# A change to a kernel

A Trainium2 kernel in raw Bass. Each change is traced through the code before it is run; then its result is given, and at the end why.

## The inputs

From the reference program:

~~~python
D_MODEL = 1024
BATCH = 1
SEQ = 512
DEPTH = 2
GRID_W = 64
CTX_LEN = 256
EPS = 1e-6
POOL_WINDOWS = (2, 4, 8, 16)
POOL_GROUPS = len(POOL_WINDOWS)
POOL_GROUP_DIM = D_MODEL // 8
POOL_WIDTH = POOL_GROUPS * POOL_GROUP_DIM
SGU_HEADS = 4
SGU_HEAD_DIM = D_MODEL // 8
SGU_WIDTH = SGU_HEADS * SGU_HEAD_DIM
CHUNK = 128
AB_IN = 2 * POOL_WIDTH + 3 * SGU_WIDTH
AB_MIX = POOL_WIDTH + SGU_WIDTH
FNET_HEADS = 4
FNET_HEAD_DIM = D_MODEL // 8
FNET_WIDTH = FNET_HEADS * FNET_HEAD_DIM
MLA_HEADS = 8
QK_NOPE = 64
QK_ROPE = 32
V_DIM = 64
Q_LORA = D_MODEL // 4
KV_LORA = D_MODEL // 8
MLA_WIDTH = MLA_HEADS * V_DIM
CD_IN = 2 * FNET_WIDTH + Q_LORA + KV_LORA + QK_ROPE + MLA_WIDTH
CD_MIX = FNET_WIDTH + MLA_WIDTH
ROPE_AXIS = QK_ROPE // 2
ROPE_BASE = 10000.0
Q_BLOCK = 128
ALPHA = (2 * DEPTH) ** 0.25
BETA = (8 * DEPTH) ** -0.25
N_EVEN = (DEPTH + 1) // 2
N_ODD = DEPTH // 2
CHUNK_2 = 64
HEAD_DIM = 64
N_HEADS_TOTAL = D_MODEL // HEAD_DIM
N_HEADS_B = N_HEADS_TOTAL // 4
def setup_inputs(seed=0):
    out = dict(first_inputs(seed))
    for name, value in second_inputs(seed + 1).items():
        if name != "x":
            out[name + "_2"] = value
    return out
def setup_inputs(seed=0):
    import zlib
    import numpy as np
    out = dict(_drawn_inputs(seed))
    spreads = {}
    factors = {'ctx': 8.0,
     'c_ctx': 5.279,
     'ab_b_mod': 8.0,
     'ab_pool_scale': 8.0,
     'ab_sgu_b': 8.0,
     'cd_b_mod': 8.0,
     'cd_q_norm': 8.0,
     'cd_kv_norm': 8.0,
     'cd_w_q_up': 6.632,
     'diff_lambda_k1_2': 8.0,
     'rel_bias_2': 2.681}
    for name, (base, spread) in spreads.items():
        noise = np.random.default_rng([zlib.crc32(name.encode()), seed]).standard_normal(out[name].shape)
        drawn = base * np.exp(spread * noise) if base else spread * noise
        out[name] = __import__('jax').numpy.asarray(drawn.astype(out[name].dtype))
    for name, factor in factors.items():
        out[name] = (out[name] * factor).astype(out[name].dtype)
    return out
~~~

## The kernel

This version passes the check below. Parts that the changes do not touch are left out, as marked.

~~~python
from contextlib import ExitStack
import math
import numpy as np
import concourse.bass as bass
from concourse import mybir
F32 = mybir.dt.float32
F32R = mybir.dt.float32r
ACT = mybir.ActivationFunctionType
ALU = mybir.AluOpType
AX = mybir.AxisListType
P = 128
D = 1024
KT = D // P
L = 512
LC = 256
LA = L + LC
NT = L // P
NC = LC // P
BANK = 512
# ... lines 20 to 23 left out
HALO = 8
# ... lines 25 to 30 left out
CW = 256
# ... lines 32 to 46 left out
CD_PIECES = {n: divmod(i, 4) for i, n in enumerate((4, 6, 7, 8, 10, 12, 14, 15, 21, 22, 23, 24, 26, 27, 28, 30))}
LATE_MOD = [("ab_w_mod", c0) for c0 in range(2 * D, 3 * D, CW)] + [("cd_w_mod", c0) for c0 in range(0, 3 * D, CW)]
# ... lines 49 to 51 left out
MOD_FIRST = (0, 4, 1, 5, 2, 6, 3, 7)
# ... lines 53 to 58 left out
for _i, _ch in enumerate((1, 2, 3, 4, 5, 8, 9)):
# ... lines 60 to 74 left out
    def mark(self, event):
        self.count += self.step
        self.values[event] = self.count
        return self.sem, self.step
# ... lines 79 to 87 left out
class Ring:
    def __init__(self, slots):
        self.slots, self.at = list(slots), 0
    def take(self):
        self.at += 1
        return self.slots[(self.at - 1) % len(self.slots)]
    def take_pair(self):
        if self.at % 2:
# ... lines 96 to 99 left out
def weight_plan():
# ... lines 101 to 104 left out
    for ch in (6, 0, 7, 1, 2, 3, 4, 5, 8, 9):
        add(("ab_in", ch), "ab_w_in", 0, "cols", ch * CW, CW, True)
    for c in range(4):
        add(("ab_out", c), "ab_w_out", 0, "rows", 256 * c, 2, True)
    for ch, (c0, n) in enumerate(CD_CHUNKS):
# ... lines 110 to 112 left out
    for c in range(4):
        add(("cd", c), "cd_w_out", 0, "rows", 256 * c, 2, True)
    for layer in range(DEPTH):
        for f in (1, 2):
            if f == 2:
                for c, (_, pieces) in enumerate(MIX_CHUNKS):
                    add(("mix_in", layer, c), "w_in_2", layer, "pieces", pieces, CW, True)
                for c in range(4):
                    add((("mix", layer), c), "w_out_2", layer, "rows", 256 * c, 2, True)
            for c in range(FF // CW):
                add(("gate", f, layer, c), f"ffn{f}_w_gate_2", layer, "cols", c * CW, CW, True)
                add(("up", f, layer, c), f"ffn{f}_w_up_2", layer, "cols", c * CW, CW, True)
            for c in (*range(FT // 2 - 3), FT // 2 - 2, FT // 2 - 1, FT // 2 - 3):
                add((("ffn", f, layer), c), f"ffn{f}_w_down_2", layer, "rows", 256 * c, 2, True)
    return plan, number
def mix_order():
# ... lines 129 to 131 left out
    def run(step, needs, *work):
        order.append(step)
        at = due(needs)
        for engine, us, event in work:
            free[engine] = at = max(free[engine], at) + us
            at += 0.15
            if event:
                made[event] = at
# ... lines 140 to 143 left out
    def step_of(stream):
# ... lines 145 to 163 left out
        if kind == "band_scores":
            return [("A", h // 2)] + [("at", i - 2)] * (i > 1), [("pe", 0.22 * n, None), ("dve", 2 * dve(n * P) + 0.1 * (n > 2), None),
                                                                ("act", act(n * P, 0.3), ("ae", i))]
        if kind == "band_turn":
            return [("ae", i)], [("pe", 0.112 * n, ("at", i)), ("act", act(n * P), ("ap", i))]
# ... lines 169 to 196 left out
    def dense():
        made[MIX_CHUNKS[0][0]], made[MIX_CHUNKS[1][0]], made["w", 2], made["w", 3] = -10.0, 2.0, 0.0, 4.0
        for c in range(2, len(MIX_CHUNKS)):
            name, j = MIX_CHUNKS[c][0]
            yield ("chunk", c), [], [("act", 1.95, None), ("dve", 2.35, ("w", c + 1))]
            if name == "V":
                for t in range(NT):
                    yield ("project_v", c, t), [("w", c)], [("pe", 2.9, None), ("act", act(CW), ("v", j, t))]
# ... lines 205 to 230 left out
    while product or any(heads) or any(streams):
        now = free["pe"]
        choices = [(due(h[1]), n, "source", n) for n, h in enumerate(heads) if h]
        choices += [(due(step_of(s)[0]), 10 + n, "stream", n) for n, s in enumerate(streams) if s]
# ... lines 235 to 251 left out
PLAN, CHUNK = weight_plan()
# ... lines 253 to 256 left out
def build(nc, A, out):
    ctx = ExitStack()
    names = [0]
    def sb(scope, name, shape, dt=F32):
        names[0] += 1
        return scope.enter_context(nc.sbuf_tensor(f"{name}_{names[0]}", shape, dt))
    with ctx:
        signals = []
        def signal(name, step=1):
            signals.append(Signal(ctx.enter_context(nc.semaphore(name)), step))
            return signals[-1]
# ... lines 268 to 273 stand in the diff
        pre_g_landed = signal("pre_g_landed", 16)
        count_landed, post_g_landed = signal("inv_count_landed", 16), signal("post_g_landed", 16)
        g_row_landed, b_row_landed = signal("g_row_landed", 16), signal("b_row_landed", 16)
        dft_d_landed, dft_l_landed, mla_landed = (signal(f"{n}_landed", 16) for n in ("dft_d", "dft_l", "mla"))
        band_landed, stick_landed = signal("band_bias_landed", 16), signal("stick_consts_landed", 16)
        lam_landed, dist_landed = signal("lambda_consts_landed", 16), signal("distances_landed", 16)
        stored = signal("stored", 16)
        psum_full = signal("psum_full")
        w_hi_made, silu_c_made, mod_row_made = signal("w_hi_made"), signal("silu_c_made"), signal("mod_row_made")
        scaled_act, h_hi_made, ab_kept = signal("scaled_by_act"), signal("h_hi_made"), signal("ab_kept")
        gb_silu, gate_row_made, normed = signal("gb_silu_made"), signal("gate_row_made"), signal("normed")
        cd_kept, squared, f_cs_made = signal("cd_kept"), signal("squared"), signal("f_cs_made")
        v_made, k_made, q_made, keys_shared = (signal(n) for n in ("v_made", "k_made", "q_made", "keys_shared"))
        exp_made, probs_turned = signal("exp_made"), signal("probs_turned_by_act")
        silu_made, ff_hi_made, mix_kept = signal("silu_made"), signal("ff_hi_made"), signal("mix_kept")
        lam_exp, stick_copied, stick_step = signal("lambda_exp_made"), signal("stick_copied"), signal("stick_step_act")
        attn_kept = signal("attention_kept_by_act")
        ln_put = signal("ln_put")
        swap_zeroed, slots_zeroed, q_turned = signal("rope_swap_zeroed"), signal("zero_rows_made"), signal("q_rope_put")
        mod_sum_made, silu_zeroed = signal("mod_sum_made"), signal("silu_zeroed")
        cols_made, mod_made, w_lo_made = signal("cols_made"), signal("mod_made"), signal("w_lo_made")
        scale_made, part_made, h_lo_made = signal("one_plus_scale_made"), signal("scaled_by_dve"), signal("h_lo_made")
        sgu_w_turned, diag_made, v_stats = signal("sgu_w_turned"), signal("gate_diag_made"), signal("v_stats_made")
        v_normed, u_gated_made, mixed = signal("v_normed"), signal("u_gated_made"), signal("mixed")
        biased, residual, kept_dve = signal("variance_biased"), signal("residual_step"), signal("latent_kept_by_dve")
        rope_step, maxed, turned_dve = signal("rope_step"), signal("row_max_made"), signal("probs_turned_by_dve")
        summed, gated, ff_lo_made = signal("reciprocal_made"), signal("up_gated"), signal("ff_lo_made")
        stick_dve = signal("stick_step_dve")
        attn_put, lam_made, weighed = signal("attention_put"), signal("lambda_made"), signal("maps_weighed")
        biased_in, ob_step = signal("scores_biased"), signal("subln_step")
        pool_biased = signal("mean_biased_by_pool")
        consts_set, zeroed, pooled = signal("consts_set"), signal("pool_in_zeroed"), signal("pooled")
        rsqrt_made, ln_made, masked, stick_cut = (signal(n) for n in ("rsqrt_made", "ln_made", "band_masked", "stick_masked"))
        bank_of, freed = {}, {}
        psum = ctx.enter_context(nc.psum_tensor("psum", [P, 8 * BANK], F32))
        def bank(b, n=BANK, off=0):
            return psum[:, b * BANK + off:b * BANK + off + n]
        def full(event, n=BANK, off=0):
            return bank(bank_of.get(event, 0), n, off)
        def rows(event, p0, p1, n=BANK, off=0):
            b = bank_of.get(event, 0)
            return psum[p0:p1, b * BANK + off:b * BANK + off + n]
        raw = [sb(ctx, "raw", [P, 2048]) for _ in range(2)]
# ... lines 317 to 328 left out
        work = [sb(ctx, "work", [P, BANK]) for _ in range(3)]
# ... lines 330 to 351 left out
        mod_row = [sb(first, "mod_row", [96, CW]) for _ in range(2)]
# ... lines 353 to 355 left out
        mod_w = [sb(mod_scope, "mod_w", [P, KT, CW]) for _ in range(8)]
# ... lines 357 to 360 left out
        late_sums = sb(sums_scope, "late_mod_w", [P, KT, CW])
# ... lines 362 to 366 left out
        v_norm = sb(ab, "v_norm", [P, 6, BANK])
# ... lines 368 to 370 left out
        late_w = [t[:, 0:3, :].rearrange("p a b -> p (a b)")[:, 0:KT * CW].rearrange("p (k n) -> p k n", n=CW) for t in (u_gated, silu_ga)]
# ... lines 372 to 455 left out
        def shape_of(c):
            _, _, kind, _, n, _ = PLAN[c]
            return (2, D) if kind == "rows" else (4 if kind == "fnet" else KT, n)
# ... lines 459 to 466 left out
        def weights(key):
            nk, n = shape_of(CHUNK[key])
            return [t[:, 0:nk * n].rearrange("p (k n) -> p k n", k=nk) for t in split_tiles(key)]
        def split_tiles(key):
            i = slot_of[key]
            if i < 2:
                return w_split[i]
            if key[0] == "ab_out":
                return ab_spare[i - 2]
            if key[0] == "cd":
                return cd_spare[i - 2]
            if key[0][0] == "mix":
                return mix_spare[i - 2]
            return [t[:, 4 * i - 8:4 * i - 4, :].rearrange("p k n -> p (k n)") for t in (ff_hi, ff_lo)]
# ... lines 481 to 487 left out
        def rows_of(hd):
            return slice(32 * ROPE_AT[hd % 4], 32 * ROPE_AT[hd % 4] + 32)
        def v_place(ch, t):
            return CW * (t % 2) if ch == 6 else 0
        def mod_turn_of(n):
            return MOD_FIRST.index(n) if n < 8 else n
# ... lines 494 to 504 left out
        work_number = {event: i for i, event in enumerate(work_order)}
# ... lines 506 to 526 left out
        def sync_program(sp):
            loaded = [0]
            def raws_to(end):
                while loaded[0] < min(end + 1, len(PLAN)):
                    c = loaded[0]
                    name, layer, kind, c0, n, _ = PLAN[c]
                    nk, width = shape_of(c)
                    if kind == "rows":
                        src = A[name][layer][c0:c0 + 2 * P, :]
                    elif kind == "pieces":
                        src = A[name][layer][:, c0[-1][0]:c0[-1][0] + c0[-1][1]]
                    else:
                        src = A[name][layer][:, c0:c0 + n]
                    dst = raw[c % 2][:, 0:nk * width].rearrange("p (k n) -> p k n", k=nk)
                    if c > 1:
                        before = key_of[c - 2]
                        if before[0] == "mod":
                            sp.wait_ge(*psum_full["modp", before[1]])
                        else:
                            sp.wait_ge(*w_lo_made[before])
                    if kind == "pieces" and len(c0) == 2:
                        first_piece = A[name][layer][:, c0[0][0]:c0[0][0] + P]
                        sp.dma_start(dst[:, :, 0:P], first_piece.rearrange("(k p) n -> p k n", p=P)).then_inc(*raw_landed[c % 2].mark(("first", c)))
                        dst = dst[:, :, P:CW]
                    sp.dma_start(dst, src.rearrange("(k p) n -> p k n", p=P)).then_inc(*raw_landed[c % 2].mark(c))
                    loaded[0] += 1
            def mod_chunk(w, c0):
                return A[w][0][:, c0:c0 + CW].rearrange("(k p) n -> p k n", p=P)
            for name, k in VECS:
                src = A[name]
                while len(src.shape) > 1:
                    src = src.rearrange("a b -> (a b)") if len(src.shape) == 2 else src.rearrange("a b c -> (a b c)")
                sp.dma_start(vec_rows[VOFF[name]:VOFF[name] + k, :], src.rearrange("(k p) -> k p", p=P)).then_inc(*vecs_landed.mark(name))
# ... lines 560 to 569 stand in the diff
                before = m - 1 if m > 12 else m - 3
                sp.wait_ge(*psum_full["modp", 8 + before if m > 2 else 7])
                w, c0 = LATE_MOD[m]
                sp.dma_start(late_w[s], mod_chunk(w, c0)).then_inc(*late_landed[s].mark(m))
            def inv_count(g):
                sp.wait_ge(*(pooled[g - 1] if g else psum_full["modp", 8 + 11]))
                sp.dma_start(inv_cnt[:, :], A["k_inv_count"][g].partition_broadcast(P)).then_inc(*count_landed.mark(g))
            raws_to(3)
            for m in range(3):
                late(m)
# ... lines 580 to 584 left out
            raws_to(4)
# ... lines 586 to 588 left out
            raws_to(5)
            for m in range(8, 12):
                late(m)
            raws_to(6)
            inv_count(0)
            late(12)
            raws_to(7)
# ... lines 596 to 598 left out
            raws_to(8)
# ... lines 600 to 602 left out
            raws_to(9)
            raws_to(CHUNK["ab_out", 0] + 2)
# ... lines 605 to 607 left out
            raws_to(CHUNK["cd_in", 0] + 5)
# ... lines 609 to 614 left out
            for i in range(4):
                if i == 2:
                    raws_to(CHUNK["cd_in", 0] + 6)
                at = rows_of(i)
                for k in range(2):
                    sp.dma_start(q_turn[:, k, :, ROPE_AT[i], :], q_heads[k][:, i::4, NOPE:QK]).then_inc(*mla_landed.mark("q_rope"))
                sp.dma_start(rope_c[at, :], A["k_rope_cos"][NOPE:QK, :]).then_inc(*mla_landed.mark("rope"))
                sp.dma_start(rope_s[at, :], A["k_rope_sin"][NOPE:QK, :]).then_inc(*mla_landed.mark("rope"))
                sp.dma_start(swap[at, at], A["k_rope_swap"][NOPE:QK, NOPE:QK]).then_inc(*mla_landed.mark("rope"))
            raws_to(CHUNK["cd_in", 0] + 6)
# ... lines 625 to 628 left out
            raws_to(CHUNK["cd", 0] + 5)
# ... lines 630 to 642 left out
            for layer in range(DEPTH):
                for s in (("ffn", 1, layer), ("mix", layer), ("ffn", 2, layer)):
                    begin = CHUNK["mix_in", layer, 0] if s[0] == "mix" else CHUNK["gate", s[1], layer, 0]
                    if s[0] == "ffn":
                        raws_to(begin + 4)
                        sp.wait_ge(*residual["scaled", before or "cd", NT - 1])
                        gains(s, layer)
                    if s[0] == "mix":
                        raws_to(begin + 3)
# ... lines 652 to 658 left out
                        raws_to(begin + 4)
                        sp.dma_start(sub_g[:, :], A["diff_subln_g_2"][layer].partition_broadcast(P)).then_inc(*lam_landed.mark(layer))
                        for i, name in enumerate(("q1", "k1", "q2", "k2")):
                            sp.dma_start(lam[:, i, :], A[f"diff_lambda_{name}_2"][layer].partition_broadcast(P)).then_inc(*lam_landed.mark(layer))
                        raws_to(CHUNK[s, 3])
# ... lines 664 to 666 left out
            raws_to(len(PLAN))
# ... lines 668 to 671 left out
        def tensor_program(pe):
# ... lines 673 to 688 left out
            def begin(key):
                pe.wait_ge(*w_lo_made[key])
                return weights(key)
            def end(key):
                psum_full.values["used", key] = psum_full.count
            def project(event, w, j, n, hi, lo, off, width, ring):
                b = claim(ring.take(), event)
                for k in range(KT):
                    m = mm3(psum[0:n, b * BANK:b * BANK + width], w[0][:, k, j:j + n], w[1][:, k, j:j + n],
                            tokens(hi, k, off, width), tokens(lo, k, off, width), k == 0, k == KT - 1)
                done(m, event)
            def project_tokens(event, w, n, hi, lo, t, ring):
                b = claim(ring.take(), event)
                for k in range(KT):
                    m = mm3(bank(b, n), tokens(hi, k, t * P, P), tokens(lo, k, t * P, P), w[0][:, k, :], w[1][:, k, :],
                            k == 0, k == KT - 1)
                done(m, event)
            def mod_product(n, w, b=None):
                event = ("modp", n)
                b = claim(rot.take() if b is None else b, event)
                for k in range(KT):
                    p0 = 32 * (k % 3)
                    m = mm(psum[p0:p0 + 32, b * BANK:b * BANK + CW], silu_c[:, k, :], w[:, k, :], k < 3, k > KT - 4)
# ... lines 712 to 721 left out
            def turn(kind, t, src, banks=None):
                for h in range(2):
                    b = claim(banks[h] if banks else rot.take(), (kind, t, h))
                    for k in range(4):
                        m = pe.transpose(bank(b, P, k * P), src[:, (4 * h + k) * P:(4 * h + k + 1) * P], ident[:, :])
# ... lines 727 to 740 left out
            def down_part(s, nk, hi, lo, c, i, off, ready, opens):
                w = weights((s, c))
                for h in range(2):
# ... lines 744 to 746 left out
                    for kk in range(2):
                        k = 2 * c + kk
                        ready(i, k, h)
                        m = mm3(bank(b), tokens(hi, k, off, P), tokens(lo, k, off, P), w[0][:, kk, h * BANK:(h + 1) * BANK],
                                w[1][:, kk, h * BANK:(h + 1) * BANK], opens and kk == 0, False)
                return m
            def down(s, nk, hi, lo, ready, follow):
                chunks = nk // 2
                last = [chunks - TAIL + c for c in range(TAIL)]
                for c in range(chunks - TAIL):
                    begin((s, c))
                    for i in range(NT):
                        m = down_part(s, nk, hi, lo, c, i, i * P, ready, c == 0)
                    done(m, ("chunk", s, c))
                    end((s, c))
                for i in range(NT):
                    order = last if i or chunks == TAIL else [last[0], last[2], last[3], last[1]]
                    for n, c in enumerate(order):
                        if i == 0:
                            pe.wait_ge(*w_lo_made[s, c])
                        m = down_part(s, nk, hi, lo, c, i, i * P, ready, chunks == TAIL and n == 0)
# ... lines 768 to 777 left out
                rot.at = 0
# ... lines 779 to 783 left out
                    b = claim(6 + j, ("xs", p, j))
                    for t in range(NT):
                        if p == 0:
                            pe.wait_ge(*x_landed[t]["all"])
                        m = pe.transpose(bank(b, P, t * P), X[:, t, (2 * p + j) * P:(2 * p + j + 1) * P], ident[:, :])
                    done(m, ("xs", p, j))
            def first_mods(p):
                for n in (p, p + 4):
                    pe.wait_ge(*mod_landed[n][n])
                    mod_product(n, mod_w[n], 4 + n // 4)
                for n in (p, p + 4):
# ... lines 795 to 801 stand in the diff
                        bank_of["v", 6, t] = t // 2
# ... lines 803 to 809 stand in the diff
                        claim(2 + j, event)
                    for k in (2 * p, 2 * p + 1):
                        m = mm3(full(event), w[0][:, k, j * P:(j + 1) * P], w[1][:, k, j * P:(j + 1) * P], main_hi[:, k, :], main_lo[:, k, :],
                                k == 0, k == KT - 1)
                    if p == 3:
                        done(m, event)
            pe.wait_ge(*silu_c_made["c_ctx"])
            features(0)
            first_mods(0)
            features(1)
# ... lines 820 to 830 left out
            rot.at = 0
# ... lines 832 to 841 left out
            for step in AB_STEPS:
# ... lines 843 to 846 left out
                elif kind == "v":
                    _, ch, t = step
                    w = begin(("ab_in", ch)) if t == 0 else weights(("ab_in", ch))
# ... lines 850 to 854 left out
                    for k in range(KT):
                        m = mm3(bank(b, CW, v_place(ch, t)), tokens(h_hi, k, t * P, P), tokens(h_lo, k, t * P, P), w[0][:, k, :], w[1][:, k, :],
# ... lines 857 to 869 left out
                elif kind == "group":
                    _, ch, j, r = step
                    w = begin(("ab_in", ch)) if j == r == 0 else weights(("ab_in", ch))
# ... lines 873 to 877 left out
                elif kind == "end":
                    end(("ab_in", step[1]))
# ... lines 880 to 894 left out
            def out_part(s, c, i, off):
                w = weights(("ab_out", c))
                for h in range(2):
# ... lines 898 to 900 left out
                    for kk in range(2):
# ... lines 902 to 904 left out
                        m = mm3(bank(b), tokens(h_hi, k, off, P), tokens(h_lo, k, off, P), w[0][:, kk, h * BANK:(h + 1) * BANK],
                                w[1][:, kk, h * BANK:(h + 1) * BANK], k == 0, k == KT - 1)
# ... lines 907 to 918 left out
            for c in range(2):
                begin(("ab_out", c))
# ... lines 921 to 931 left out
            for i in range(NT):
                for c in (2, 3):
                    if i == 0:
                        begin(("ab_out", c))
# ... lines 936 to 952 left out
            rot.at = 0
# ... lines 954 to 972 left out
            for ch in range(8):
                w = begin(("cd_in", ch))
# ... lines 975 to 991 left out
            def rope(event, src):
                b = claim(rot.take(), event)
                done(mm(bank(b), swap[:, :], src, True, True), event)
# ... lines 995 to 1024 left out
            def pair_keys(p):
                for r, (off, n) in enumerate(RANGES):
# ... lines 1027 to 1035 left out
            for c in range(2):
                w = begin(("fnet", c))
# ... lines 1038 to 1047 left out
            for n in range(len(seq) + 2):
                if n < len(seq):
# ... lines 1050 to 1060 left out
                    for r, (off, width) in enumerate(RANGES):
# ... lines 1062 to 1074 left out
                if 0 <= n - 2 < len(seq):
# ... lines 1076 to 1081 left out
                    for k in range(6):
                        for p0 in (0, 64):
                            m = mm(psum[p0:p0 + 64, b * BANK:b * BANK + 64], probsT[(n - 2) % 2][:, k * P + p0:k * P + p0 + 64],
# ... lines 1085 to 1104 left out
            def first_groups(s, groups, to):
                for half_ in range(2):
                    pe.wait_ge(*h_lo_made["rt", s, 2 * half_ + 1, 1])
                    for n, (event, key, j) in enumerate(groups):
                        w = begin(key) if half_ == 0 and j == 0 else weights(key)
# ... lines 1110 to 1115 left out
            def ffn(f, layer, before, more):
# ... lines 1117 to 1119 left out
                for c in range(1, FF // CW):
                    for kind in ("gate", "up"):
                        w = begin((kind, f, layer, c))
# ... lines 1123 to 1129 left out
            def mixing(layer, before):
                s = ("mix", layer)
                proj, soft, stick = Ring([0, 1]), Ring([2, 3, 4]), Ring([5, 6, 7])
                first_groups(before, [(("feature", s, piece[0]), ("mix_in", layer, c), j)
                                      for c in range(2) for j, piece in enumerate(MIX_CHUNKS[c][1])], s)
                chunk = [None]
                def attend(v, h, t, b, pt):
                    for k in range(t + 1):
                        for p0 in (0, 64):
                            m = mm(psum[p0:p0 + 64, b * BANK:b * BANK + 64], pt[:, k * P + p0:k * P + p0 + 64], v[:, k, h * 64:(h + 1) * 64],
                                   k == 0, k == t)
                    return m
                def turn_probs(event, src, t):
                    b = claim(soft.take(), event)
                    for k in range(t + 1):
                        m = pe.transpose(bank(b, P, k * P), src[:, k * P:(k + 1) * P], ident[:, :])
# ... lines 1146 to 1151 left out
                for step in MIX_ORDER:
                    kind = step[0]
                    if kind == "chunk":
# ... lines 1155 to 1157 left out
                        begin(chunk[0])
                    elif kind == "project":
                        _, c, j, half_ = step
                        event, w = ("feature", s, MIX_CHUNKS[c][1][j][0], 0), weights(chunk[0])
# ... lines 1162 to 1167 left out
                    elif kind == "project_v":
                        _, c, t = step
                        project_tokens(("value", s, c, t), weights(chunk[0]), CW, h_hi, h_lo, t, proj)
# ... lines 1171 to 1179 left out
                    elif kind == "band_turn":
                        _, i, h, t = step
                        pe.wait_ge(*exp_made["a", s, i])
                        turn_probs(("at", s, i), band_slot(i), t)
# ... lines 1184 to 1210 left out
                    elif kind == "stick_scores":
                        h = step[1]
                        p0 = 64 * (h % 2)
                        for part, (tiles, o) in enumerate((((0,), 0), ((1, 3), 512), ((2,), 1024))):
# ... lines 1215 to 1232 left out
                    elif kind == "stick_values":
# ... lines 1234 to 1237 left out
                        pe.wait_ge(*stick_step["weights", s, h])
                        for kt in range(NT):
                            m = mm(psum[p0:p0 + 64, b * BANK + kt * P:(b + 1) * BANK], v_c[:, kt, h * 64:(h + 1) * 64],
# ... lines 1241 to 1244 left out
                    elif kind == "assemble_turn":
                        t = step[1]
                        for part, (k0, k1) in enumerate(((0, 3), (3, 5))):
# ... lines 1248 to 1256 left out
                    elif kind == "out":
                        _, t, c = step
                        if c == 0:
                            soft.slots, soft.at = ([2, 3, 4, 5, 6, 7], [4, 5, 6, 7], [6, 7], [0, 1])[t], 0
                        if t == 0:
                            pe.wait_ge(*w_lo_made[s, c])
# ... lines 1263 to 1271 left out
                rot.at = 0
# ... lines 1273 to 1278 left out
        def scalar_program(act):
# ... lines 1280 to 1290 left out
            def split_hi(key):
                c = CHUNK[key]
                nk, n = shape_of(c)
                act.wait_ge(*raw_landed[c % 2][c])
# ... lines 1295 to 1298 left out
                act.activation(split_tiles(key)[0][:, 0:nk * n], raw[c % 2][:, 0:nk * n], ACT.Copy).then_inc(*w_hi_made.mark(key))
            def split_at(c):
                if c < len(PLAN) and PLAN[c][5]:
                    split_hi(key_of[c])
            def split_piece(c, i):
                key = ("cd", c)
                if i == 0:
                    act.wait_ge(*raw_landed[CHUNK[key] % 2][CHUNK[key]])
                    act.wait_ge(*psum_full["used", ("fnet", c)] if c < 2 else psum_full["queries", HEADS // 2 - 1])
                at = slice(i * BANK, (i + 1) * BANK)
                act.activation(split_tiles(key)[0][:, at], raw[CHUNK[key] % 2][:, at], ACT.Copy).then_inc(*w_hi_made.mark((key, i)))
            def copy(o, event, src, kept, name=None, func=ACT.Copy, **kw):
                act.wait_ge(*psum_full[event])
                act.activation(o, src, func, **kw).then_inc(*kept.mark(name or event))
# ... lines 1313 to 1318 left out
            def mod_copy(n):
                i = mod_turn_of(n)
                if i > 1:
                    act.wait_ge(*psum_full["modt", i - 2 if i > 9 else MOD_FIRST[i - 2]])
                event = ("modp", n)
                copy(mod_row[i % 2][:, :], event, rows(event, 0, 96, CW), mod_row_made, n)
            def turn(kind, t, hi, off, scale, shift):
# ... lines 1326 to 1335 left out
                act.activation(tokens(hi, slice(0, 4), off, P), wv, ACT.Copy).then_inc(*h_hi_made.mark(event))
# ... lines 1337 to 1339 left out
                act.activation(tokens(hi, slice(4, 8), off, P), wv, ACT.Copy).then_inc(*h_hi_made.mark(event))
            def split_hi_of(event, o, src, ready):
                act.wait_ge(*ready)
                act.activation(o, src, ACT.Copy).then_inc(*h_hi_made.mark(event))
            def gate_copy(event, s, h):
                copy(gate_rows[:, s, h * BANK:(h + 1) * BANK], event, full(event), gate_row_made)
# ... lines 1346 to 1355 left out
            def turn_hi(s, t):
                for h in range(2):
                    event = ("rt", s, t, h)
                    act.wait_ge(*psum_full[event])
                    act.activation(main_hi[:, 4 * h:4 * h + 4, t * P:(t + 1) * P], full(event).rearrange("p (k n) -> p k n", k=4),
                                   ACT.Copy).then_inc(*h_hi_made.mark(event))
            def residual_square(s, t):
# ... lines 1363 to 1366 left out
                act.activation(wide[0][:, :], psum[:, 2 * t * BANK:(2 * t + 2) * BANK], ACT.Square, scale=D ** -0.5,
# ... lines 1368 to 1388 left out
            def features(p):
                event, k = ("xs", p, 0), 2 * p
                w = work_tile(event)
                act.wait_ge(*work_free(event))
                act.wait_ge(*scale_made["ab", p])
                act.wait_ge(*psum_full[event])
                act.activation(w[:, :], full(event), ACT.Identity, scale=scale1[:, k, 0:1], bias=mod_ab[:, k, 0:1]).then_inc(*scaled_act.mark(event))
                freed[event] = scaled_act[event]
                act.wait_ge(*scaled_act[event])
                act.activation(main_hi[:, k, :], w[:, :], ACT.Copy).then_inc(*h_hi_made.mark(event))
                event = ("xs", p, 1)
# ... lines 1400 to 1412 stand in the diff
                if kind == "turn":
                    t = step[1]
                    turn("xt", t, h_hi, t * P, scale1[:, :, 1], mod_ab[:, 0:8, 1])
                elif kind == "split":
                    split_at(CHUNK["ab_in", step[1]])
                elif kind == "mod":
                    mod_copy(step[1])
                elif kind == "gate":
                    gate_copy(step, step[1], step[2])
                elif kind in ("group", "made"):
                    _, ch, j, r = step
# ... lines 1424 to 1494 left out
            for hd in range(4):
# ... lines 1496 to 1499 left out
                if hd == 1:
                    act.wait_ge(*rope_step["rope", "kr"])
                    for i in range(4):
                        at = rows_of(i)
                        act.activation(kT[i][at, :], krT[at, :], ACT.Copy).then_inc(*keys_shared.mark(i))
# ... lines 1505 to 1508 left out
            def pair_keys(p):
                if p > 1:
                    act.wait_ge(*psum_full["scores", 2 * p - 3, NT - 1, 0])
                for r, (off, n) in enumerate(RANGES):
                    event = ("keys", p, r)
                    for hd in (2 * p, 2 * p + 1):
                        p0 = 64 * (hd % 2)
                        copy(kT[hd % 4][p0:p0 + NOPE, off:off + n], event, rows(event, p0, p0 + NOPE, n), k_made, (hd, r))
                    freed[event] = k_made[hd, r]
            def pair_queries(p):
                event = ("queries", p)
                for hd in (2 * p, 2 * p + 1):
                    p0 = 64 * (hd % 2)
                    copy(qT[hd % 4][p0:p0 + NOPE, :], event, rows(event, p0, p0 + NOPE), q_made, ("head", hd))
# ... lines 1523 to 1533 left out
            for n in range(len(seq) + 2):
                if n < len(seq):
# ... lines 1536 to 1540 left out
                    act.activation(probs[n % 2][:, :], psum[:, b * BANK:b * BANK + LA], ACT.Exp, bias=stat("mla", n, 1, 2), scale=SC,
# ... lines 1542 to 1544 left out
                if 0 <= n - 1 < len(seq):
# ... lines 1546 to 1548 left out
                    copy(probsT[(n - 1) % 2][:, 0:BANK], event, full(event), probs_turned, ("mla", *seq[n - 1]))
# ... lines 1550 to 1561 left out
            def first_groups(before, sinks, split_after):
                for half_ in range(2):
                    for n, sink in enumerate(sinks):
# ... lines 1565 to 1571 left out
            def ffn(f, layer, before, more):
# ... lines 1573 to 1582 left out
                def up(k, half_, off, n):
                    event = ("up", s, k, half_)
                    act.wait_ge(*gated[event])
                    act.activation(ff_hi[:, k, off:off + n], work[used.index((k, half_)) % 3][:, 0:n], ACT.Copy).then_inc(*ff_hi_made.mark(event))
# ... lines 1587 to 1589 left out
                for c in range(1, FF // CW):
# ... lines 1591 to 1598 left out
            def mixing(layer, before):
# ... lines 1600 to 1606 left out
                for step in MIX_ORDER:
# ... lines 1608 to 1629 left out
                    elif kind == "band_turn":
                        _, i, h, t = step
                        event = ("at", s, i)
# ... lines 1633 to 1652 left out
                    elif kind == "stick_scores":
# ... lines 1654 to 1656 left out
                        for part, (o, n) in enumerate(((0, 512), (512, 512), (1024, 256))):
# ... lines 1658 to 1666 left out
                    elif kind == "stick_exp":
# ... lines 1668 to 1670 left out
                        act.activation(z[:, :], z[:, :], ACT.Exp).then_inc(*stick_step.mark(("weights", s, h)))
                    elif kind == "stick_values":
# ... lines 1673 to 1675 left out
                        copy(q_c[p0:p0 + 64, h // 2, :], event, rows(event, p0, p0 + 64), stick_step, ("values", s, h))
                    elif kind == "stick_split":
# ... lines 1678 to 1680 left out
                        for i in range(3):
                            act.activation(main_hi[:, 5 + i, :], q_c[:, i, :], ACT.Copy).then_inc(*h_hi_made.mark(("stick", s, i)))
                        split_at(CHUNK[s, 2])
                        split_at(CHUNK[s, 3])
                    elif kind == "assemble_turn":
                        t = step[1]
                        for part, (k0, k1) in enumerate(((0, 3), (3, 5))):
# ... lines 1688 to 1703 left out
        def vector_program(dve):
            def split_lo(key):
                c = CHUNK[key]
                nk, n = shape_of(c)
                hi, lo = split_tiles(key)
                dve.wait_ge(*w_hi_made[key])
                dve.tensor_tensor(lo[:, 0:nk * n], raw[c % 2][:, 0:nk * n], hi[:, 0:nk * n].bitcast(F32),
                                  ALU.subtract).then_inc(*w_lo_made.mark(key))
            def split_at(c):
                if c < len(PLAN) and PLAN[c][5]:
                    split_lo(key_of[c])
            def split_piece(c, i):
                key = ("cd", c)
                hi, lo = split_tiles(key)
                at = slice(i * BANK, (i + 1) * BANK)
                dve.wait_ge(*w_hi_made[key, i])
                dve.tensor_tensor(lo[:, at], raw[CHUNK[key] % 2][:, at], hi[:, at].bitcast(F32),
                                  ALU.subtract).then_inc(*w_lo_made.mark(key if i == 3 else (key, i)))
            def split_lo_of(event, o, src, hi):
                dve.wait_ge(*h_hi_made[event])
                dve.tensor_tensor(o, src, hi.bitcast(F32), ALU.subtract).then_inc(*h_lo_made.mark(event))
# ... lines 1725 to 1743 left out
            def turn(kind, t, hi, lo, off, scale, shift):
# ... lines 1745 to 1753 left out
                for h in range(2):
                    event = (kind, t, h)
                    ks = slice(4 * h, 4 * h + 4)
                    split_lo_of(event, tokens(lo, ks, off, P), work_tile(event)[:, :].rearrange("p (k n) -> p k n", k=4), tokens(hi, ks, off, P))
# ... lines 1758 to 1762 left out
            def layer_norm(s, t, tile, grow, g_row):
                event, y = ("y", s, t), psum[:, 2 * t * BANK:(2 * t + 2) * BANK]
# ... lines 1765 to 1772 left out
                for h in range(2):
                    w, sl = work_tile(("lnw", s, t, h)), slice(h * BANK, (h + 1) * BANK)
# ... lines 1775 to 1781 left out
                for h in range(2):
                    m = dve.bn_stats(stat("ln", i, 6 * h, 6 * h + 6), tile[:, h * BANK:(h + 1) * BANK])
# ... lines 1784 to 1788 left out
                if s == "cd":
# ... lines 1790 to 1792 left out
                    dve.scalar_tensor_tensor(out=tile, in0=tile, scalar=stat("ln", i, 12, 13), in1=g_row[:, :], op0=ALU.subtract,
# ... lines 1794 to 1808 left out
            def turn_lo(s, t):
                for h in range(2):
                    event = ("rt", s, t, h)
                    ks, at = slice(4 * h, 4 * h + 4), slice(t * P, (t + 1) * P)
                    split_lo_of(event, main_lo[:, ks, at], full(event).rearrange("p (k n) -> p k n", k=4), main_hi[:, ks, at])
                    freed[event] = h_lo_made[event]
            def residual_add(s, t):
                event, y, w = ("y", s, t), psum[:, 2 * t * BANK:(2 * t + 2) * BANK], wide[0]
# ... lines 1817 to 1841 left out
                        split_at(first_chunk + chunks + 1)
            def features(p):
                for n in (p, p + 4):
                    mod_turn(n)
                dve.wait_ge(*mod_made[p + 4])
                dve.tensor_scalar(scale1[:, 2 * p:2 * p + 2, :], mod_ab[:, 8 + 2 * p:10 + 2 * p, :], 1.0, None, ALU.add).then_inc(*scale_made.mark(("ab", p)))
                event, k = ("xs", p, 1), 2 * p + 1
                w = work_tile(event)
                dve.wait_ge(*work_free(event))
                dve.wait_ge(*psum_full[event])
# ... lines 1852 to 1865 stand in the diff
                heads = [4 * t + hd for hd in range(4)]
                places = [full(("v", 6 + hd // 2, t), P, hd % 2 * P + v_place(6 + hd // 2, t)) for hd in range(4)]
                dve.wait_ge(*psum_full["v", 7, t])
                for i, ps in zip(heads, places):
                    m = dve.bn_stats(stat("v", i, 0, 6), ps)
                m.then_inc(*v_stats.mark((t, 0)))
                dve.wait_ge(*v_stats[t, 0])
                for i in heads:
                    m = dve.bn_aggr(stat("v", i, 6, 8), stat("v", i, 0, 6))
                m.then_inc(*v_stats.mark((t, 1)))
# ... lines 1876 to 1878 left out
                for hd, i, ps in zip(range(4), heads, places):
                    m = dve.tensor_scalar(v_norm[:, t, hd * P:(hd + 1) * P], ps, stat("v", i, 6, 7), stat("v", i, 8, 9), ALU.subtract, ALU.mult)
# ... lines 1881 to 1883 left out
            for step in AB_STEPS:
# ... lines 1885 to 1890 left out
                elif kind == "split":
                    split_at(CHUNK["ab_in", step[1]])
# ... lines 1893 to 1937 left out
            for n, event in enumerate(AB_MID):
# ... lines 1939 to 2047 left out
            def pair_ropes(p):
                if p > 1:
                    dve.wait_ge(*psum_full["scores", 2 * p - 3, NT - 1, 0])
                for hd in (2 * p, 2 * p + 1):
                    at = rows_of(hd)
                    dve.tensor_copy(qT[hd % 4][at, :], q_rope[at, hd // 4, :]).then_inc(*q_turned.mark(hd))
# ... lines 2054 to 2067 left out
            for n in range(len(seq) + 2):
                if n < len(seq):
# ... lines 2070 to 2072 left out
                    dve.tensor_reduce(stat("mla", n, 0, 1), psum[:, b * BANK:b * BANK + LA], AX.X, ALU.max).then_inc(*maxed.mark(("raw", event)))
                    dve.wait_ge(*maxed["raw", event])
# ... lines 2075 to 2079 left out
                if 0 <= n - 1 < len(seq):
# ... lines 2081 to 2085 left out
                    dve.tensor_copy(probsT[(n - 1) % 2][:, BANK:LA], full(event, LA - BANK)).then_inc(*turned_dve.mark(("mla", hd, t)))
# ... lines 2087 to 2110 left out
            def first_groups(before, sinks, split_after):
                for half_ in range(2):
                    for n, sink in enumerate(sinks):
# ... lines 2114 to 2119 left out
            def ffn(f, layer, before, more):
                s = ("ffn", f, layer)
                used = []
                def up(k, half_, off, n):
# ... lines 2124 to 2130 left out
                    dve.tensor_tensor(ff_lo[:, k, off:off + n], w, ff_hi[:, k, off:off + n].bitcast(F32), ALU.subtract).then_inc(*ff_lo_made.mark(event))
                sinks = [lambda half_: None] * 2 + [lambda half_, j=j: up(j, half_, *HALVES[half_]) for j in range(2)]
                first_groups(before, sinks, CHUNK["gate", f, layer, 1])
                for c in range(1, FF // CW):
# ... lines 2135 to 2140 left out
            def mixing(layer, before):
# ... lines 2142 to 2150 left out
                def minus_lambda():
                    dve.wait_ge(*lam_exp[s])
                    dve.tensor_tensor(lam_s[:, 4:5], lam_s[:, 2:3], lam_s[:, 3:4], ALU.subtract).then_inc(*lam_made.mark(("difference", s)))
# ... lines 2154 to 2156 left out
                for step in MIX_ORDER:
# ... lines 2158 to 2166 left out
                    elif kind == "band_scores":
# ... lines 2168 to 2173 left out
                        if i > 1:
                            dve.wait_ge(*psum_full["at", s, i - 2])
# ... lines 2176 to 2242 left out
                    elif kind == "stick_sums":
# ... lines 2244 to 2249 left out
                        dve.tensor_tensor(z[:, o:o + width], z[:, o:o + width], full(event, width), ALU.subtract).then_inc(*stick_dve.mark(("sums", s, h, kt)))
# ... lines 2251 to 2266 left out
                    elif kind == "assemble_turn":
# ... lines 2268 to 2273 left out
                        for part, (k0, k1) in enumerate(((0, 3), (3, 5))):
                            event, n, at = ("ot", s, t, part), k1 - k0, slice(t * P, (t + 1) * P)
                            split_lo_of(event, main_lo[:, k0:k1, at], full(event, n * P).rearrange("p (k n) -> p k n", k=n), main_hi[:, k0:k1, at])
# ... lines 2277 to 2295 left out
        def gpsimd_program(pool):
# ... lines 2297 to 2306 left out
            for g, window in enumerate(POOL_WINDOWS):
# ... lines 2308 to 2311 left out
                src, width, span, side = pooled_in[:, g, :], LA + 3 * HALO, 1, 0
                while span < window:
                    width -= span
                    dst = sums[:, side, :]
                    pool.tensor_tensor(dst[:, 0:width], src[:, 0:width], src[:, span:span + width], ALU.add).then_inc(*pooled.mark(("sum", g, span)))
                    pool.wait_ge(*pooled["sum", g, span])
                    src, side, span = dst, 1 - side, 2 * span
                for r, (off, n) in enumerate(RANGES):
                    o, a = PAD_OFF[r] - window // 2, pooled_in[:, g, PAD_OFF[r]:PAD_OFF[r] + n]
                    pool.tensor_tensor(src[:, o:o + n], src[:, o:o + n], inv_cnt[:, off:off + n], ALU.mult).then_inc(*pooled.mark(("mean", g, r)))
                    pool.wait_ge(*pooled["mean", g, r])
                    pool.tensor_tensor(a, src[:, o:o + n], a, ALU.subtract).then_inc(*pooled.mark(g))
# ... lines 2324 to 2399 left out
def shape_constants():
# ... lines 2401 to 2418 left out
    rows = []
    for w in POOL_WINDOWS:
# ... lines 2421 to 2424 left out
        rows.append(np.concatenate(row))
# ... lines 2426 to 2434 left out
def kernel(**inputs):
# ... lines 2436 to 2445 left out
    A = {n: nc.dram_tensor(f"in_{n}", a.shape, mybir.dt.from_np(a.dtype), kind="ExternalInput").ap()
# ... lines 2447 to 2451 left out
~~~

## The check

Each version is built for the chip and then run in the instruction-level simulator with its race detector on. The run must end, and the outputs must be finite and agree with the reference within bounds. A version can fail by a data race, a semaphore race, a deadlock, NaN or inf, wrong values, a read of memory that it has not written, or a refusal by the build. The simulator fills memory that was never written with NaN and refuses most reads of bytes that still belong to an earlier tile.

## Change 1, to the kernel above

~~~diff
--- before.py
+++ after.py
@@ -268,6 +268,7 @@
         vecs_landed, ident_landed = signal("vectors_landed", 16), signal("ident_landed", 16)
         x_landed, ctx_landed = [signal(f"x_landed_{i}", 16) for i in range(NT)], signal("ctx_landed", 16)
         raw_landed = [signal(f"raw_landed_{i}", 16) for i in range(2)]
+        rows_landed = [signal(f"first_rows_landed_{i}", 16) for i in range(4)]
         mod_landed = [signal(f"mod_w_landed_{i}", 16) for i in range(8)]
         late_landed = [signal(f"late_mod_landed_{i}", 16) for i in range(3)]
         pool_w_landed, sgu_w_landed, sgu_b_landed = (signal(f"{n}_landed", 16) for n in ("pool_w", "sgu_w", "sgu_b"))
@@ -560,10 +561,14 @@
             sp.dma_start(ident[:, :], A["k_ident"]).then_inc(*ident_landed.mark("all"))
             for t in range(NT):
                 sp.dma_start(X[:, t, :], A["x"][0, t * P:(t + 1) * P, :]).then_inc(*x_landed[t].mark("all"))
-            for n in MOD_FIRST:
-                sp.dma_start(mod_w[n][:, :, :], mod_chunk("ab_w_mod", n * CW)).then_inc(*mod_landed[n].mark(n))
-                if n == 4:
-                    raws_to(1)
+            for p in range(4):
+                for c, ch in enumerate((6, 0)):
+                    src = A["ab_w_in"][0][2 * p * P:2 * (p + 1) * P, ch * CW:(ch + 1) * CW]
+                    sp.dma_start(raw[c][:, p * BANK:(p + 1) * BANK].rearrange("p (k n) -> p k n", k=2),
+                                 src.rearrange("(k p) n -> p k n", p=P)).then_inc(*rows_landed[p].mark("both"))
+                for n in (p, p + 4):
+                    sp.dma_start(mod_w[n][:, :, :], mod_chunk("ab_w_mod", n * CW)).then_inc(*mod_landed[n].mark(n))
+            loaded[0] = 2
             sp.dma_start(CTX[:, :, :], A["ctx"][0].rearrange("(t p) d -> p t d", p=P)).then_inc(*ctx_landed.mark("all"))
             def late(m):
                 s = m % 3 if m < 12 else 0
@@ -795,7 +800,8 @@
                     mod_turn(n, 4 + n // 4)
             def parts_of(p):
                 pe.wait_ge(*h_lo_made["xs", p, 1])
-                w = begin(("ab_in", 6)) if p == 0 else weights(("ab_in", 6))
+                pe.wait_ge(*w_lo_made[("ab_in", 0) if p == 3 else ("rows", 0, p)])
+                w = weights(("ab_in", 6))
                 for t in range(NT):
                     if p == 0 and t % 2 == 0:
                         claim(t // 2, ("v", 6, t + 1))
@@ -803,7 +809,7 @@
                     for k in (2 * p, 2 * p + 1):
                         mm3(full(("v", 6, t), CW, v_place(6, t)), tokens(h_hi, k, t * P, P), tokens(h_lo, k, t * P, P), w[0][:, k, :],
                             w[1][:, k, :], k == t % 2 == 0, k == KT - 1)
-                w = begin(("ab_in", 0)) if p == 0 else weights(("ab_in", 0))
+                w = weights(("ab_in", 0))
                 for j in range(2):
                     event = ("ab", 0, j, 0)
                     if p == 0:
@@ -1400,13 +1406,13 @@
                 act.wait_ge(*part_made["sum", event])
                 act.activation(main_hi[:, k + 1, :], work_tile(event)[:, :], ACT.Copy).then_inc(*h_hi_made.mark(event))
             for p in range(4):
+                for ch in (6, 0):
+                    c, at = CHUNK["ab_in", ch], slice(p * BANK, (p + 1) * BANK)
+                    act.wait_ge(*rows_landed[p]["both"])
+                    act.activation(split_tiles(("ab_in", ch))[0][:, at], raw[c][:, at], ACT.Copy).then_inc(*w_hi_made.mark(("rows", ch, p)))
                 mod_copy(p)
                 mod_copy(p + 4)
-                if p == 0:
-                    split_at(CHUNK["ab_in", 6])
                 features(p)
-                if p == 0:
-                    split_at(CHUNK["ab_in", 0])
             turn("xt", 4, h_hi, L, scale1[:, :, 1], mod_ab[:, 0:8, 1])
             for step in AB_STEPS:
                 kind = step[0]
@@ -1852,14 +1858,16 @@
                 dve.wait_ge(*scale_made["ab", p])
                 dve.tensor_scalar(w[:, :], full(event), scale1[:, k, 0:1], mod_ab[:, k, 0:1], ALU.mult, ALU.add).then_inc(*part_made.mark(("sum", event)))
                 freed[event] = part_made["sum", event]
-                if p == 0:
-                    split_at(CHUNK["ab_in", 6])
                 dve.wait_ge(*part_made["sum", event])
                 for j in range(2):
                     split_lo_of(("xs", p, j), main_lo[:, 2 * p + j, :], work_tile(("xs", p, j))[:, :], main_hi[:, 2 * p + j, :])
-                if p == 0:
-                    split_at(CHUNK["ab_in", 0])
             for p in range(4):
+                for ch in (6, 0):
+                    c, at = CHUNK["ab_in", ch], slice(p * BANK, (p + 1) * BANK)
+                    hi, lo = split_tiles(("ab_in", ch))
+                    dve.wait_ge(*w_hi_made["rows", ch, p])
+                    dve.tensor_tensor(lo[:, at], raw[c][:, at], hi[:, at].bitcast(F32),
+                                      ALU.subtract).then_inc(*w_lo_made.mark(("ab_in", ch) if p == 3 else ("rows", ch, p)))
                 features(p)
             turn("xt", 4, h_hi, h_lo, L, scale1[:, :, 1], mod_ab[:, 0:8, 1])
             def v_norms(t):
~~~

### Trace

1. Hunks in order.
   - Signals: four new DMA semaphores, `rows_landed[0..3]`, step 16.
   - Sync: the `MOD_FIRST` loop with `raws_to(1)` becomes a loop over `p` that sends quarter chunks into `raw[0]` and `raw[1]`, then `mod_w[p]` and `mod_w[p+4]`; `loaded[0] = 2` follows.
   - PE `parts_of`: two `begin` calls at p=0 become one wait per `p` on `w_lo_made`.
   - ACT: two `split_at` calls at p=0 become two quarter copies per `p`, marked `("rows", ch, p)` on `w_hi_made`.
   - DVE: two `split_at` calls inside `features(0)` become two quarter subtractions before each `features(p)`, marked on `w_lo_made`.

2. Semaphore count. The printed signals sum to a little over 100, and the change adds 4. The Trainium skill's overview gives 256 hardware semaphores per NeuronCore, of which some are reserved, so space is likely enough. No SBUF or PSUM tensor is added.

3. Quarter geometry. For p=0 the source is rows 0:256, columns 1536:1792 for ch 6 and 0:256 for ch 0. `"(k p) n -> p k n"` with p=128 gives [128, 2, 256]. The destination `raw[c][:, 0:512]` viewed with k=2 is [128, 2, 256]. For p=2 the rows are 512:768 and the columns of raw 1024:1536. For p=3 they are 768:1024 and 1536:2048. A full chunk has KT*n = 8*256 = 2048 columns with k outermost, so contraction tiles 2p and 2p+1 occupy columns 512p to 512p+511. The quarters tile the chunk exactly, and `parts_of(p)` reads `for k in (2 * p, 2 * p + 1)`. Shapes and offsets agree.

4. Does `enumerate((6, 0))` in the sync program name the same raw slots as `c = CHUNK["ab_in", ch]` on ACT and DVE? The plan adds `for ch in (6, 0, 7, ...)`. The removed `raws_to(1)` loaded plan entries 0 and 1, and the removed splits consumed chunks 6 and 0 with no further load between, so their indices are 0 and 1. Slots match: `raw[0]` holds ch 6 and `raw[1]` holds ch 0.

5. Completion of the paired DMAs. `rows_landed[p].mark("both")` runs twice, so the count goes 16, then 32, and `values["both"]` ends at 32. ACT waits `rows_landed[p]["both"]`. Could increments of one DMA fill the wait while the other is in flight? The skill's DMA page warns about two DMAs sharing a semaphore when a wait below the total is used. Here 32 is the whole total of that semaphore and no wait at 16 is printed, so the wait needs both full counts. Each `p` has its own semaphore. Could the stored value be 16 where ACT reads it? The second `mark` overwrites the first under the same event, just as `"rope"` is marked repeatedly; how forward references are resolved is left out, but both marks are made in the sync program. The line `self.values[event] = self.count` settles the value at 32.

6. Values on `w_lo_made`. DVE marks ("rows",6,0)=1, ("rows",0,0)=2, then 3, 4 for p=1, 5, 6 for p=2, then ("ab_in",6)=7 and ("ab_in",0)=8, if no earlier mark exists. PE waits for 2, 4, 6, 8. These are later than the ch 6 marks of the same `p`, so one wait covers both chunks. DVE completes in queue order: the PSUM page calls its queue strict FIFO, and all increments come from this one engine. Each subtraction waits `w_hi_made["rows", ch, p]`, so the ACT write of the hi half is ordered before PE by the same chain. Every name that is waited on has a writer: p=3 uses ("ab_in", 0), p<3 uses ("rows", 0, p).

7. Reuse of raw. `loaded[0] = 2` makes `raws_to(3)` start with c=2, which waits `w_lo_made[before]` with before ("ab_in",6), value 7. That is the p=3 quarter; the three earlier ch 6 subtractions have smaller counts, and their ACT reads precede them through `w_hi_made`. The c=3 load waits value 8 likewise. So no DMA overwrites a quarter still to be read. `raw_landed[0]` now has its first mark at c=2, and `split_hi` looks up the event c, so the lower number is consistent. Does anyone still ask for `raw_landed[0][0]` or `raw_landed[1][1]`? Only `split_hi` and `split_piece` print such waits; the two calls for these chunks are removed. AB_STEPS is not printed in full, but it had no reason to split these chunks a second time in the passing kernel.

8. Does a wait cycle form? Sync now holds at `raws_to(3)` until the p=3 subtraction, where formerly p=0 sufficed. Everything the first loops need is issued earlier: vectors, `ident`, X, all eight `mod_w`, and CTX sits before `raws_to(3)` as well. `late(m)` comes after, and its loads feed products numbered 8 and up, which follow the first eight.
   ACT at p=0: wait rows 0, two copies, `mod_copy(0)`, `mod_copy(4)`, `features(0)`. DVE at p=0: wait those copies, two subtractions, `features(0)`. For p=1 ACT's copies come after its `features(0)`, which waits `part_made["sum", event]` from DVE's `features(0)`; that DVE work follows only the p=0 copies. The same holds for p=2 and p=3.
   PE `parts_of(p)` first waits `h_lo_made["xs", p, 1]`, made by DVE inside `features(p)`, which DVE reaches only after the quarter p subtractions. The new PE wait is therefore already met at that point and cannot add a cycle, wherever the unprinted lines 820 to 830 place `parts_of`.

9. Removed blocks. ACT's `split_at` carried the wait on `raw_landed`; `rows_landed` replaces it. The unprinted lines 1295 to 1298 of `split_hi` may hold a wait for a free split tile. Chunks 0 and 1 are the first in the plan, so no earlier plan chunk can be in `w_split`. An unseen use of those tiles as scratch cannot be excluded from print, but nothing shown does so. DVE's split sat between `tensor_scalar` and `dve.wait_ge(*part_made["sum", event])`; that wait stays, so the same-engine read of the work tile is still held. The two `begin` calls did nothing but wait and return weights.

10. Operand legality. ACT copies SBUF F32 into the split tile, the same form as `split_hi` over 512 columns. DVE subtracts two SBUF inputs starting at partition 0, so both start in one quadrant, with no quadrant hazard. `hi[:, at].bitcast(F32)` slices before the cast, as `split_piece` does. The mod loads keep the order 0, 4, 1, 5, 2, 6, 3, 7. New loop names are locals of their programs, and the printed nested functions bind their own `c`, `hi`, `lo` and `at`.

11. PSUM. `parts_of` keeps its claims, starts and accumulations; only the moment when weights are ready is finer. Products for k in the pair read only quarter p, so no unwritten column of `w_split` is read.

12. Weighing. No fault was found. The riskiest new access is the c=2 load into `raw[0]` while quarters are split one at a time; `w_lo_made.mark(("ab_in", ch) if p == 3 else ...)` puts the name that sync waits for on the last quarter and closes it. What remains is the unprinted part of `split_hi` and the Signal lookup. The forecast is a pass.

Verdict before the run: it passes the check (chance of passing: 90 in 100).

### Result

The version passed the check.

## Why change 1 passed

A near version failed with a semaphore race:

~~~text
SemaphoreRace: Activation (I-15855) waits for semaphore $107 raw_landed_0 >= 16, which can be met by SP (I-66) (incremented it to 16) and also by SP (I-78) (incremented it to 64): on hardware the wait may pass after either.
~~~

From that version to this one:

~~~diff
--- before.py
+++ after.py
@@ -269,4 +269,5 @@
         x_landed, ctx_landed = [signal(f"x_landed_{i}", 16) for i in range(NT)], signal("ctx_landed", 16)
         raw_landed = [signal(f"raw_landed_{i}", 16) for i in range(2)]
+        rows_landed = [signal(f"first_rows_landed_{i}", 16) for i in range(4)]
         mod_landed = [signal(f"mod_w_landed_{i}", 16) for i in range(8)]
         late_landed = [signal(f"late_mod_landed_{i}", 16) for i in range(3)]
@@ -565,5 +566,5 @@
                     src = A["ab_w_in"][0][2 * p * P:2 * (p + 1) * P, ch * CW:(ch + 1) * CW]
                     sp.dma_start(raw[c][:, p * BANK:(p + 1) * BANK].rearrange("p (k n) -> p k n", k=2),
-                                 src.rearrange("(k p) n -> p k n", p=P)).then_inc(*raw_landed[c].mark(("rows", p)))
+                                 src.rearrange("(k p) n -> p k n", p=P)).then_inc(*rows_landed[p].mark("both"))
                 for n in (p, p + 4):
                     sp.dma_start(mod_w[n][:, :, :], mod_chunk("ab_w_mod", n * CW)).then_inc(*mod_landed[n].mark(n))
@@ -1408,5 +1409,5 @@
                 for ch in (6, 0):
                     c, at = CHUNK["ab_in", ch], slice(p * BANK, (p + 1) * BANK)
-                    act.wait_ge(*raw_landed[c]["rows", p])
+                    act.wait_ge(*rows_landed[p]["both"])
                     act.activation(split_tiles(("ab_in", ch))[0][:, at], raw[c][:, at], ACT.Copy).then_inc(*w_hi_made.mark(("rows", ch, p)))
                 mod_copy(p)
~~~

The place most likely to break is the wait for a quarter chunk. The sync queue issues four row transfers into each of `raw[0]` and `raw[1]` with no wait between them, so all can be in flight together.

The near version marked them all on `raw_landed[c]` and had ACT wait `raw_landed[c]["rows", p]`. For c=0 the marks are 16, 32, 48 and 64. The message shows that the wait for 16 can be met by I-66 or by I-78, which it lists at 64: a later quarter's increments could release ACT for the first. The Trainium skill's page on DMA states the rule: two transfers in flight on one semaphore can fill each other's waits, so only a wait for the full count proves landing.

Here `rows_landed[p].mark("both")` gives each p its own semaphore with two transfers, 16 + 16 = 32, and `act.wait_ge(*rows_landed[p]["both"])` waits for 32. No smaller wait on it is printed, so no subset of increments suffices. `raw_landed` now begins with plan entries 2 and 3, whose loads wait for the p=3 subtractions under `("ab_in", 6)` and `("ab_in", 0)`. The pass agrees in the simulator; a chip run is not run.

The trace in hindsight. The forecast was right. Step 5 decided it: it asked whether one transfer's increments could fill the wait while the other is in flight, and closed it with 32 as the semaphore's whole total, which is exactly what separates this version from the near one.

The recount agrees: 103 printed signals before the four new ones, quarter columns 0 to 511 up to 1536 to 2047, `w_lo_made` at 2, 4, 6, 8 under step 6's stated condition.

Steps 4 and 9 leaned on left-out parts of `weight_plan` and `split_hi`, and step 7 on the unprinted AB_STEPS. The pass settles those doubts, and the forward lookup in step 5, for the simulator.

To carry over. When one load is cut into several DMAs issued without waits between them, check for each semaphore that every wait counts each increment on it that is ordered neither after that wait nor after the increments it counts; an intermediate count of such unordered increments is not proof that a given piece landed.
